# A change to a kernel

A Trainium2 kernel in Tile. Each change is traced through the code before it is run; then its result is given, and at the end why.

## The inputs

From the reference program:

~~~python
D_MODEL = 1024
BATCH = 1
SEQ = 256
DEPTH = 1
GRID_W = 64
CTX_LEN = 256
EPS = 1e-6
S5_WIDTH = D_MODEL // 2
S5_GROUP = 16
S5_GROUPS = S5_WIDTH // S5_GROUP
S5_STATE = 64
GDN_HEADS = 4
GDN_DK = 128
GDN_DV = 128
GDN_QK = GDN_HEADS * GDN_DK
GDN_V = GDN_HEADS * GDN_DV
GDN_CONV_CH = 2 * GDN_QK + GDN_V
CONV_K = 5
CHUNK = 64
N_EXPERTS = 32
TOP_K = 4
D_EXPERT = D_MODEL
SWIGLU_LIMIT = 7.0
SWIGLU_ALPHA = 1.702
N_BRANCH = 2
IN_SPLITS = (S5_WIDTH, GDN_CONV_CH, GDN_V, 2 * GDN_HEADS, 2 * GDN_HEADS, N_BRANCH * D_MODEL)
IN_COLS = sum(IN_SPLITS)
kernel_name = "hybrid_s5_gdn_moe_prefix_dit_block"
_first_inputs = setup_inputs
_narrow_inputs = setup_inputs
~~~

The reference program's inputs, by name, type and shape:

~~~text
x: float32 [1, 256, 1024]
c: float32 [1, 1024]
ctx: float32 [1, 256, 1024]
c_ctx: float32 [1024]
w_mod: float32 [1, 1024, 6144]
b_mod: float32 [1, 6144]
norm1: float32 [1, 1024]
w_in: float32 [1, 1024, 4624]
s5_lam_re: float32 [1, 2, 32, 64]
s5_lam_im: float32 [1, 2, 32, 64]
s5_log_step: float32 [1, 2, 32]
s5_b_re: float32 [1, 2, 32, 64, 16]
s5_b_im: float32 [1, 2, 32, 64, 16]
s5_c_re: float32 [1, 2, 32, 16, 64]
s5_c_im: float32 [1, 2, 32, 16, 64]
s5_d: float32 [1, 512]
s5_w_glu: float32 [1, 512, 512]
s5_b_glu: float32 [1, 512]
gdn_conv: float32 [1, 5, 1536]
gdn_a_log: float32 [1, 2, 4]
gdn_dt_bias: float32 [1, 2, 4]
gdn_norm: float32 [1, 128]
w_branch_a: float32 [1, 512, 1024]
w_branch_b: float32 [1, 512, 1024]
w_out: float32 [1, 1024, 1024]
norm2: float32 [1, 1024]
w_router: float32 [1, 1024, 32]
b_router: float32 [1, 32]
w_gate_up: float32 [1, 32, 1024, 2048]
b_gate_up: float32 [1, 32, 2048]
w_down: float32 [1, 32, 1024, 1024]
b_down: float32 [1, 32, 1024]
norm_f: float32 [1024]
~~~

## The kernel

This version passes the check below. Parts that the changes do not touch are left out, as marked.

~~~python
import math
from contextlib import ExitStack, contextmanager
import concourse.bass as bass
import concourse.tile as tile
from concourse import mybir
F32 = mybir.dt.float32
F32R = mybir.dt.float32r
I32 = mybir.dt.int32
U32 = mybir.dt.uint32
AF = mybir.ActivationFunctionType
OP = mybir.AluOpType
PSUM = bass.MemoryType.PSUM
DRAM = bass.MemoryType.DRAM
D = 1024
# ... lines 15 to 18 left out
def dram(ap, off, dims):
    return bass.AP(tensor=ap.tensor, offset=ap.offset + off, ap=dims)
class Kern:
    def __init__(self, tc, I, out):
        self.tc, self.nc, self.I, self.out = tc, tc.nc, I, out
# ... lines 24 to 26 left out
            self.con = es.enter_context(tc.tile_pool(name="con", bufs=1))
            self.dr = es.enter_context(tc.tile_pool(name="dr", bufs=1, space=DRAM))
            self.ps = es.enter_context(tc.tile_pool(name="ps", bufs=2, space=PSUM))
            self.consts()
            self.wk = es.enter_context(tc.tile_pool(name="wk", bufs=1))
# ... lines 32 to 34 left out
    TAGS = dict(s1=(1024, 2), s5=(512, 4), p5=(512, 3), g1=(1024, 2), g5=(512, 3), c2=(256, 4), rw=(544, 2), cs=(4, 3),
                sg=(256, 1), sd=(128, 1), kq=(1024, 1))
    REGS = ("H0", "H1", "R0", "R1", "R2", "R3", "U", "XC", "XL", "V", "Q", "PA", "PB", "GA", "K")
    def w(self, shape, name, tag=None, dt=F32):
        if tag is None:
            return self.con.tile(list(shape), dt, name=name)
        size, bufs = self.TAGS[tag]
        n = 1
        for x in shape[1:]:
            n *= x
        assert n <= size, (name, n)
        return self.wk.tile(list(shape), dt, name=name, tag=tag, bufs=bufs)
    def r(self, reg, name):
        assert reg in self.REGS
        return self.wk.tile([128, 2048], F32, name=name, tag="r" + reg, bufs=1)
    LD = 5
    def ld(self, name, dt=F32):
        return self.wk.tile([128, 2048], dt, name=name, tag="ld", bufs=self.LD)
    def pt(self, tag, name="ps"):
        return self.ps.tile([128, 512], F32, name=name, tag=tag, bufs=2)
# ... lines 55 to 68 left out
    def tt(self, out, a, b, op, eng=None):
        (eng or self.nc.vector).tensor_tensor(out, a, b, op=op)
    def act(self, out, in_, func, **kw):
        self.nc.scalar.activation(out, in_, func, **kw)
    def consts(self):
        nc, con, I = self.nc, self.con, self.I
# ... lines 75 to 87 left out
            nc.gpsimd.affine_select(self.st[s], self.ones[s, :64], pattern=[[-sg, 64]], compare_op=OP.is_gt,
                                    fill=0.0, base=0, channel_multiplier=sg)
        self.up = con.tile([128, 128], F32, name="up")
        nc.gpsimd.affine_select(self.up, self.ones, pattern=[[1, 128]], compare_op=OP.is_gt,
                                fill=0.0, base=0, channel_multiplier=-1)
        self.eye = con.tile([128, 16], F32, name="eye")
        nc.vector.tensor_copy(self.eye, self.ident[:, 0:16])
        for cg in range(1, 4):
# ... lines 96 to 109 stand in the diff
        self.tr(p[:, :128], rows, self.ident)
        nc.vector.tensor_copy(self.cols[:, r0:r0 + r], p[:, :r])
    VECS = [("c", 8), ("c_ctx", 8), ("norm1", 8), ("gdn_conv", 60), ("gdn_norm", 1)]
# ... lines 113 to 121 stand in the diff
    def front(self):
# ... lines 123 to 137 stand in the diff
        for x in self.ORDER.split():
            n, _, times = x.partition("*")
            n, _, pr = n.partition("@")
            for _ in range(int(times or 1)):
                p0 = tc.cur_priority
                if pr:
                    tc.cur_priority = p0 + int(pr)
                self.rank = tc.cur_priority
                if n in step:
                    next(step[n])()
                else:
                    getattr(self, n)()
                if pr:
                    tc.cur_priority = p0
        self.rank = None
        assert not any([list(x) for x in step.values()])
# ... lines 154 to 163 stand in the diff
        nc.gpsimd.memset(self.sc, 0.0)
        c0 = self.col["c"]
# ... lines 166 to 172 stand in the diff
                    ps.append(self.pt("o"))
                if (j, b) == ((0, 0) if nb == 1 else (4, 1)):
                    bm = self.w([128, 512], "modrow", tag)
                    nc.gpsimd.memset(bm, 0.0)
                    for x in range(2):
# ... lines 178 to 184 stand in the diff
                    self.mm(p[32 * q:32 * q + 32], self.sc[:, j, 1 - b:33 - b], t[:, 512 * q:512 * q + 512],
                            start=(j == 0 and b == 0), stop=last, tile_position=(0, 32 * q))
                if last:
                    self.modrow = bm
                    self.tt(bm, bm, p, OP.add)
                    if nb == 2:
                        self.modd = self.dr.tile([2, 4, 512], F32, name="modd")
                        for x in range(2):
# ... lines 193 to 203 stand in the diff
            self.tr(p[:, 128 * b:128 * b + 128], self.modrow[:, 128 * b:128 * b + 128], self.ident)
        v = p.rearrange("p (b q r) -> p q b r", q=4, r=32)
        self.hsh = self.con.tile([128, 2, 8], F32, name="hsh")
        self.ha = self.con.tile([128, 2, 8], F32, name="ha")
        n1 = self.col["norm1"]
        for wh in range(2):
            nc.vector.tensor_copy(self.hsh[:, wh].rearrange("p (q b) -> p q b", b=4), v[:, 0:2, :, wh])
            nc.vector.scalar_tensor_tensor(
# ... lines 212 to 216 left out
    def modvecs(self):
        nc = self.nc
        v = [[self.w([128, 512], nm, tag) for _ in range(2)]
             for nm, tag in (("gt1", "s5"), ("sh2", "s5"), ("a2", "p5"), ("n2", "g5"))]
        for h in range(2):
            for i in range(3):
                nc.scalar.dma_start(v[i][h], dram(self.modd, i * D + 512 * h, [[0, 128], [1, 512]]))
            nc.scalar.dma_start(v[3][h], dram(self.I["norm2"], 512 * h, [[0, 128], [1, 512]]))
            nc.vector.scalar_tensor_tensor(v[2][h], v[2][h], 1.0, v[3][h], op0=OP.add, op1=OP.mult)
        self.gt1, self.sh2, self.a2 = v[:3]
    def load_x(self):
# ... lines 228 to 236 stand in the diff
        for t, a, b, off in ((0, 0, 128, 64), (1, 0, 64, 192), (1, 64, 128, 0)):
            x, v = dram(ap, off * D, [[D, b - a], [1, D]]), tile(t, a, b)
            eng.dma_start(v, x) if load else eng.dma_start(x, v)
    def load_h(self):
# ... lines 241 to 247 stand in the diff
        rs = self.w([128, 4], "rs")
        self.rstd(rs, ss, 1.0 / D)
# ... lines 250 to 257 stand in the diff
        for j in range(8):
            p = self.pt("pg"[j % 2])
            for t in range(4):
                self.tr(p[:, 128 * t:128 * t + 128], xn[t // 2][:, t % 2, 128 * j:128 * j + 128],
# ... lines 262 to 267 stand in the diff
                for s, w in ((C, 1), (L, 0)):
                    a, b = self.ha[:, w, j:j + 1], self.hsh[:, w, j:j + 1]
                    self.act(hhj[:, s].bitcast(F32R), x[:, s], AF.Identity, scale=a, bias=b)
# ... lines 271 to 279 stand in the diff
            v, u = (x[i].rearrange("p (j t) -> p j t", j=4) for x in (h, hi))
            self.act(v[:, :, :256].bitcast(F32R), u[:, :, 256:], AF.Copy)
        self.hx2 = self.hl
    def rstd(self, out, ss, scale):
        G = self.nc.gpsimd
        G.tensor_scalar(out, ss, scale, EPS, op0=OP.mult, op1=OP.add)
        self.tt(out, out, self.mhalf[:, :out.shape[-1]], OP.pow, G)
    def rs2(self, out, ss):
        self.nc.vector.scalar_tensor_tensor(out, ss[:, 0:1], EPS, ss[:, 1:2], op0=OP.add, op1=OP.add)
        self.tt(out, out, self.mhalf[:, :1], OP.pow, self.nc.gpsimd)
# ... lines 290 to 305 stand in the diff
        self.tt(outr, outr, tmp, OP.subtract, eng)
        self.tt(outi, ar, bi, OP.mult, eng)
        self.tt(tmp, ai, br, OP.mult, eng)
        self.tt(outi, outi, tmp, OP.add, eng)
    def s5_prep(self):
        nc, wk = self.nc, self.wk
        V = nc.vector
        L = self.L
        k_ = [0]
        def new():
            k_[0] += 1
            return L[:, k_[0] - 1]
# ... lines 318 to 325 left out
        V.tensor_scalar(k, k, 12582912.0, None, op0=OP.add)
# ... lines 327 to 353 left out
        PW = self.r("R3", "PW")[:, :576].rearrange("p (c s g) -> p c s g", c=2, s=9)
        tmp = self.w([128, 4, 32], "pwt", "c2")
# ... lines 356 to 359 left out
        for n in (1, 2, 4):
            x = slice(1, 1 + n)
            o = slice(1 + n, 1 + 2 * n)
            br = PW[:, 0, n:n + 1].to_broadcast([128, n, 32])
            bi = PW[:, 1, n:n + 1].to_broadcast([128, n, 32])
            self.cmul(PW[:, 0, o], PW[:, 1, o], PW[:, 0, x], PW[:, 1, x], br, bi, tmp[:, :n])
# ... lines 366 to 380 left out
        self.cmul(self.BB[:, :, 0], self.BB[:, :, 1], self.raw[:, 0], self.raw[:, 1], frb, fib,
                  self.w([128, 32, 16], "bbt", "s5"))
        self.PD = PD
    def s5_C(self):
        nc = self.nc
        CC = [self.w([128, 32, 16], "CC", "s5") for _ in range(3)]
        for t, i, x in zip(CC, (2, 2, 3), (1.0, -1.0, -1.0)):
            self.act(t, self.raw[:, i], AF.Copy, scale=x)
        self.CC, self.R = CC, {}
# ... lines 390 to 396 stand in the diff
        CC = self.CC
        s0 = 0 if d == 0 else 1
        rr, ri = (self.r(x, f"R{d}") for x in reg)
        vr = rr.rearrange("p (g j c) -> p g j c", g=16, j=8)
        vi = ri.rearrange("p (g j c) -> p g j c", g=16, j=8)
        for hb in range(4):
            t4 = self.w([128, 4, 8, 16], "rtmp", "g5")
            eng = self.eng(self.ENG_R, 4 * d + hb)
            h = slice(4 * hb, 4 * hb + 4)
            gh = slice(16 * d + 4 * hb, 16 * d + 4 * hb + 4)
            self.tt(vr[:, h], self.bc(CC[0][:, gh]), self.pw(d, 0, s0, hb), OP.mult, eng)
            self.tt(t4, self.bc(CC[2][:, gh]), self.pw(d, 1, s0, hb), OP.mult, eng)
            self.tt(vr[:, h], vr[:, h], t4, OP.add, eng)
            self.tt(vi[:, h], self.bc(CC[2][:, gh]), self.pw(d, 0, s0, hb), OP.mult, eng)
            self.tt(t4, self.bc(CC[1][:, gh]), self.pw(d, 1, s0, hb), OP.mult, eng)
            self.tt(vi[:, h], vi[:, h], t4, OP.add, eng)
        self.R[d, 0] = rr.rearrange("p (g k) -> p g k", g=16)
# ... lines 414 to 420 stand in the diff
        for cg in range(4):
            gm = (cg % 2) * 2 + cg // 2
            nc.sync.dma_start(dsk[32 * cg:32 * cg + 16], dram(self.I["s5_d"], gm * 16, [[1, 16], [64, 8]]),
                              allow_slow_non_contiguous=True)
        kd = self.dr.tile([32, 4, 8, 240], F32, name="kd")
        for b in range(2):
            for d in range(2):
                q = self.pt("s")
# ... lines 429 to 439 left out
                k0 = KS[b][:, :, 112:128]
                if d == 0:
                    self.act(KS[b][:, :, 112:240], qv, AF.Copy)
# ... lines 443 to 446 left out
                else:
                    self.act(KS[b][:, :, 0:112], qv[:, :, 0:112], AF.Copy)
                    self.tt(k0, k0, qv[:, :, 112:128], OP.add)
            nc.scalar.dma_start(kd[:, :, 4 * b:4 * b + 4].rearrange("h c s k -> c h (s k)"), KS[b].rearrange("p s k -> p (s k)"))
# ... lines 451 to 456 left out
    def s5_P(self, d):
        nc = self.nc
        s0 = 1 if d == 0 else 0
        dst = [self.r(x, f"P{d}").rearrange("p (g n) -> p g n", g=16) for x in (("PA", "PB") if d == 0 else ("R2", "V"))]
        for hb in range(4):
            gh = slice(16 * d + 4 * hb, 16 * d + 4 * hb + 4)
            v = [self.w([128, 4, 8, 16], f"pt{i}", "s5") for i in range(3)]
            self.cmul(v[0], v[1], self.bc(self.BB[:, gh, 0]), self.bc(self.BB[:, gh, 1]),
                      self.pw(d, 0, s0, hb), self.pw(d, 1, s0, hb), v[2], self.eng(self.ENG_P, 4 * d + hb))
            for c in range(2):
                q = self.pt("s")
                for i in range(4):
                    self.tr(q[:, 128 * i:128 * i + 128], v[c][:, i].rearrange("p j c -> p (j c)"),
                                        self.ident)
                self.act(dst[c][:, 4 * hb:4 * hb + 4], q.rearrange("p (g n) -> p g n", g=4), AF.Copy)
# ... lines 472 to 479 stand in the diff
    def split(self, hi, lo, x):
        self.act(hi, x, AF.Copy)
# ... lines 482 to 489 stand in the diff
        left = {n: iter([c + x // 2 if x % 2 == 0 else None for x in range(b)]) for n, (c, b) in self.W_IN.items()}
        for x in self.ORDER.split():
            n, _, times = x.partition("*")
            n = n.partition("@")[0]
            for _ in range(int(times or 1)):
                for c in [next(left[n], None)] if n in left else []:
                    if c is not None:
                        yield c
    def win_load(self):
        c = next(self.wins, None)
        if c is not None:
            t = self.ld("win")
            self.nc.sync.dma_start(t, dram(self.I["w_in"], c * 128 * 2048, [[2048, 128], [1, 2048]]))
            self.winq.append((c, t.rearrange("p (x j c) -> p x j c", x=2, j=8)))
        return c is not None
    def win(self, n, b):
# ... lines 506 to 510 left out
        w = self.ld("wsp", F32R).rearrange("p (x j c) -> p x j c", x=2, j=8)
# ... lines 512 to 514 left out
    def three(self, w, out):
        wh, wl = w
        prod = [(a[j], b[j]) for js in (range(4), range(4, 8)) for a, b in ((wh, self.hh), (wl, self.hh), (wh, self.hl))
                for j in js]
        for i, (a, b) in enumerate(prod):
# ... lines 520 to 533 left out
    def proj_u(self):
# ... lines 535 to 537 left out
        def step(b):
            if b == 0:
                ut.append(self.r("XL", "ut").rearrange("p (b j c) -> p b j c", b=4, j=8))
            if b < 4:
                p = self.proj_cm("u", b)
                self.act(ut[0][:, b], p.rearrange("p (c j) -> p j c", j=8), AF.Copy)
                nc.scalar.dma_start(us[b], ut[0][:, b])
                return
            self.U = self.r("U", "U").rearrange("p (g c) -> p g c", g=32)
            for j in range(8):
# ... lines 548 to 556 stand in the diff
            for q in range(4):
                j = 2 * q + i
                self.mm(p[32 * q:32 * q + 32], w[:, j], h[j].bitcast(F32), start=(n == 0), stop=(n == 3),
                        tile_position=(0, 32 * q))
        self.baT = self.w([128, 512], "baT", "g5")
        self.act(self.baT, p, AF.Copy)
    def conv(self, nm, c0, dst, h):
        nc = self.nc
        cw = self.col["gdn_conv"]
        rows = slice(4, 8) if nm == "q" else slice(0, 8)
        nr = rows.stop - rows.start
        rt = self.raws[h % 2]
        if nm == "q":
            a, b = (x.rearrange("p (r t) -> p r t", t=64) for x in self.proj_lat("q", h))
            self.act(rt[:, rows, 2:66], a, AF.Copy)
            self.tt(rt[:, rows, 2:66], rt[:, rows, 2:66], b, OP.add)
        else:
            pv = self.proj_cm(nm, h).rearrange("p (r t) -> p r t", t=64)
            self.act(rt[:, rows, 2:66], pv, AF.Copy)
# ... lines 576 to 578 left out
        acc = self.w([128, 8, 64], "cacc", "p5")
        for k in range(5):
            sc = self.cols[:, cw + k * 12 + blk:cw + k * 12 + blk + 1]
            if k == 0:
                self.act(acc[:, rows], rt[:, rows, 0:64], AF.Copy, scale=sc)
            else:
                nc.vector.scalar_tensor_tensor(acc[:, rows], rt[:, rows, k:k + 64], sc, acc[:, rows],
                                               op0=OP.mult, op1=OP.add)
        th = self.w([128, 8, 64], "cth", "p5")
        self.act(th[:, rows], acc[:, rows], AF.Tanh, scale=0.5)
        nc.vector.scalar_tensor_tensor(dst[h].rearrange("p (r t) -> p r t", t=64), th[:, rows], 1.0,
                                       acc[:, rows], op0=OP.add, op1=OP.mult)
    def l2(self, nm, dst, n):
        nt = n // 128
        pc = self.pt("g")
        for h in range(4):
            sq = self.w([128, 512], "sq", "p5")
# ... lines 596 to 598 left out
        rn = self.w([128, 16], "rn" + nm)[:, :4 * nt]
        self.nc.vector.tensor_scalar(rn, pc[:, :4 * nt], 4 * EPS, None, op0=OP.add)
        self.tt(rn, rn, self.mhalf[:, :4 * nt], OP.pow, self.nc.gpsimd)
        for h in range(4):
# ... lines 603 to 606 left out
            if nm == "q":
# ... lines 608 to 610 left out
    def proj_k(self):
        self.raws = [self.w([128, 8, 68], f"raw{i}", "rw") for i in range(2)]
        for t in self.raws:
            self.nc.gpsimd.memset(t, 0.0)
        def step(h):
            if h == 0:
                k = self.r("K", "kT")
# ... lines 618 to 620 left out
    def l2k(self):
        self.l2("k", self.kT, 512)
    def l2q(self):
# ... lines 624 to 638 left out
    def gate(self):
        def step(h):
            x, y = self.proj_lat("gate", h)
            gx, th = (self.w([128, 256], n, "p5") for n in ("gx", "gth"))
# ... lines 643 to 647 left out
    def br(self):
        self.gs, self.gsr = [], []
        def step(b):
            if b % 8 == 0:
                g = self.r(("PA", "PB")[b // 8], "gs").rearrange("p (b t) -> p b t", b=8)
                self.gsr.append(g)
                self.gs += [g[:, i] for i in range(8)]
            x, y = self.proj_lat("br", b)
# ... lines 656 to 659 left out
    def branch_a(self):
        nc, I = self.nc, self.I
        wa = []
        def step(b):
            if b == 0:
                for x in ("H0", "H1"):
                    t = self.r(x, "wa")
                    wa.extend([t[:, :D], t[:, D:]])
                for q in range(4):
                    gm = (q % 2) * 2 + q // 2
                    nc.sync.dma_start(wa[q], dram(I["w_branch_a"], gm * 16 * D, [[64 * D, 8], [D, 16], [1, D]]))
# ... lines 671 to 676 left out
    def s5_in0(self):
        self.s5_in(0, self.P[0])
    def s5_in1(self):
        self.s5_in(1, self.P[1])
    def s5_in(self, d, P):
        if d == 0:
            self.XC = self.r("Q", "XC").rearrange("p (s d c g) -> p s d c g", d=2, c=2, g=16)
            self.XL = self.r("XL", "XL").rearrange("p (s d c g) -> p s d c g", d=2, c=2, g=16)
        XC, XL = self.XC, self.XL
        for c in range(2):
            for hb in range(2):
                p = self.pt("s")
                for s in range(8):
                    g2 = 8 * hb + s
                    for par in range(2):
                        self.mm(p[64 * par:64 * par + 64, 64 * s:64 * s + 64],
                                P[c][:, g2, 64 * par:64 * par + 64], self.U[:, 2 * g2 + par],
# ... lines 694 to 697 left out
                if d == 0:
                    self.act(XL[:, 1:32, d, c, g], pv[:, 32:63], AF.Copy)
                    self.act(XL[:, 0:1, d, c, g], pv[:, 63:64], AF.Copy)
                else:
                    self.act(XL[:, 0:31, d, c, g], pv[:, 33:64], AF.Copy)
                    self.act(XL[:, 31:32, d, c, g], pv[:, 32:33], AF.Copy)
    def s5_scan(self):
        nc, wk = self.nc, self.wk
        XC, XL = self.XC, self.XL
# ... lines 707 to 728 left out
        ENG[0].tensor_copy(XL[:, 24, 0], XC[:, 31, 0])
        ENG[1].tensor_copy(XL[:, 23, 1], XC[:, 0, 1])
    def s5_steps(self):
        G = self.nc.gpsimd
        XL = self.XL
        A8 = self.A8.rearrange("p c n (d g) -> p c n d g", d=2)
        u1, u2 = (self.w([128, 2, 2, 16], f"scu{i}") for i in range(2))
        def at(s0, s1):
            s0, s1 = (s0 - 8) % 32, (s1 - 8) % 32
            v = XL[:, 0]
# ... lines 739 to 750 left out
    def s5_out(self):
        nc, wk, I = self.nc, self.wk, self.I
        z = self.w([128, 8, 8, 16], "z", "s1")
        for b in range(2):
            p = self.pt("s")
            for sl in range(4):
                slot = 4 * b + sl
                for cg in range(4):
                    g = 4 * slot + (cg % 2) * 2 + cg // 2
                    o = p[32 * cg:32 * cg + 32, 128 * sl:128 * sl + 128]
                    self.mm(o, self.U[:, g, 32:64], self.T[cg // 2][:, 8 * (cg % 2) + slot],
                            start=(sl == 0), stop=False, skip_group_check=True, tile_position=(0, 32 * cg))
            for sl in range(4):
                slot = 4 * b + sl
                for d in range(2):
                    for c in range(2):
                        for cg in range(4):
# ... lines 768 to 770 left out
                            self.mm(o, self.XL[r, :, d, c, g2], self.R[d, c][r, g2],
# ... lines 772 to 775 left out
    def s5_glu(self):
        nc, I, z = self.nc, self.I, self.z
# ... lines 778 to 785 left out
        wg = self.ld("wglu").rearrange("p (q c) -> p q c", q=4)
        wg = [wg[:, q] for q in range(4)]
        bg = self.w([128, 4], "bg")
        for q in range(4):
            gm = (q % 2) * 2 + q // 2
            nc.sync.dma_start(wg[q], dram(I["s5_w_glu"], gm * 16 * 512, [[64 * 512, 8], [512, 16], [1, 512]]))
            nc.sync.dma_start(bg[:, q:q + 1], dram(I["s5_b_glu"], gm * 16, [[64, 8], [1, 16], [1, 1]]),
# ... lines 793 to 805 left out
        for hf in range(2):
            p = self.pt("p")
            for q2 in range(2):
                for t in range(2):
                    self.tr(p[:, 256 * q2 + 128 * t:256 * q2 + 128 * t + 128],
                                        gl[t][:, 2 * hf + q2].rearrange("p s c -> p (s c)"), self.ident)
            for q2 in range(2):
                q = 2 * hf + q2
# ... lines 814 to 816 left out
    def gdn_e(self):
        nc, wk, I = self.nc, self.wk, self.I
        V = nc.vector
# ... lines 820 to 833 left out
        for d in range(2):
# ... lines 835 to 837 left out
            nc.sync.dma_start(al[s, 0], dram(I["gdn_a_log"], 4 * d, [[0, 64], [1, 4]]))
            nc.sync.dma_start(al[s, 1], dram(I["gdn_dt_bias"], 4 * d, [[0, 64], [1, 4]]))
        V.tensor_scalar(beta, braw, -87.0, None, op0=OP.max)
        self.act(beta, beta, AF.Exp, scale=-1.0)
        V.tensor_scalar(beta, beta, 1.0, None, op0=OP.add)
# ... lines 843 to 851 left out
        V.tensor_scalar(t2, t1, 2.0, None, op0=OP.add)
# ... lines 853 to 858 left out
        V.scalar_tensor_tensor(t3, t3, 1.0, t1, op0=OP.add, op1=OP.mult)
        V.tensor_scalar(t0, t0, 0.0, None, op0=OP.max)
        V.scalar_tensor_tensor(t0, t3, 2.0, t0, op0=OP.mult, op1=OP.add)
# ... lines 862 to 877 left out
        A = self.r("R3", "A").rearrange("p (x j) -> p x j", j=64)
        stb = self.st[:, None, :].to_broadcast([128, 8, 64])
        for h in range(4):
            G = self.eng(self.ENG_E, h)
# ... lines 882 to 893 left out
    def gdn_a(self):
        nc, V, A = self.nc, self.nc.vector, self.gd[0]
# ... lines 896 to 906 left out
        for d in range(2):
            for b in range(2):
                s = slice(64 * d + 32 * b, 64 * d + 32 * b + 32)
                c = slice(32 * b, 32 * b + 32)
                src = A[s, :, c]
                if d == 1:
                    V.transpose(At[s], src)
                    src = At[s]
                nc.scalar.dma_start(ad[d, b].rearrange("x i j -> i x j"), src)
        M = self.w([128, 32, 32], "M", "g1")
# ... lines 917 to 924 stand in the diff
            self.tt(tv, M[:, j + 1:, j:j + 1].to_broadcast([128, ni, ncol]),
                    Y[:, j:j + 1, :ncol].to_broadcast([128, ni, ncol]), OP.mult)
            self.tt(Y[:, j + 1:, :ncol], Y[:, j + 1:, :ncol], tv, OP.subtract)
        yd = self.dr.tile([2, 2, 32, 32, 32], F32, name="yd")
        nc.scalar.dma_start(yd.rearrange("d b x i j -> (d b x) i j"), Y)
        self.yd = yd
    def gdn_b0(self):
        nc = self.nc
        V, G = nc.vector, nc.gpsimd
        A, beta, g, eg, ekd, beg, dl = self.gd
        V.tensor_scalar(beta, beta, 0.5, None, op0=OP.mult)
        self.vb = vb = [self.r(x, "vb").rearrange("p (x h v) -> p x h v", x=4, h=4) for x in ("R2", "XC")]
        self.kd = kd = [self.r(x, "kd").rearrange("p (x v) -> p x v", v=128) for x in ("XL", "U")]
        self.nW = kb = [self.r(x, "nW").rearrange("p (x v) -> p x v", v=128) for x in ("R0", "R1")]
        def tokmaj(src, h, x0, tag):
            p = self.pt(tag)
            for i in range(4):
                a, b = (64 * self.seat(x) for x in (x0 + i, (x0 + i + 1) % 8))
                o = slice(128 * i, 128 * i + 128)
                if b == a + 64:
                    self.tr(p[:, o], src[h][:, a:a + 128], self.ident)
                else:
                    self.mm(p[:64, o], src[h][:, a:a + 64], self.ident, start=True, stop=True)
                    self.mm(p[64:, o], src[h][:, b:b + 64], self.ident, start=True, stop=True)
            return p.rearrange("p (x v) -> p x v", v=128)
        for h in range(4):
            for xh in range(2):
                x0, hx = 4 * xh, slice(8 * (h % 2) + 4 * xh, 8 * (h % 2) + 4 * xh + 4)
# ... lines 953 to 955 left out
                self.tt(kb[h // 2][:, hx], p, sc4(beg), OP.mult)
                self.tt(kd[h // 2][:, hx], p, sc4(ekd), OP.mult)
# ... lines 958 to 964 left out
        for hb in range(2):
            D = self.w([128, 2, 4, 64], "D", "g5")
            W = self.w([128, 2, 4, 64], "W2", "g5")
            for d in range(2):
                e = lat(eg, d, hb)
                for a, b in ((slice(0, 3), slice(1, 4)), (slice(3, 4), slice(0, 1))):
                    self.tt(D[H[d], :, a], e[:, :, b], self.ident[H[d], None, None, H[d]].to_broadcast([64, 2, b.stop - b.start, 64]),
                            OP.mult, G)
                self.tt(W[H[d]], lat(g, d, hb), bc(self.le[H[d]]), OP.mult, G)
            for d in range(2):
                p = self.pt("g")
                self.mm(p, self.ones[H[d]], flat(D[H[d]]), start=True, stop=True)
# ... lines 977 to 992 left out
    def gdn_b1(self):
        nc = self.nc
        V, G = nc.vector, nc.gpsimd
# ... lines 996 to 1004 left out
        Y = (Yt, Yb)
        M1 = [self.w([128, 16, 32], "M1", "s5") for _ in range(2)]
        LH = ((slice(0, 32), slice(32, 64)), (slice(96, 128), slice(64, 96)))
        for grp in range(2):
            p = self.pt("g")
            for d, (rl, rh) in enumerate(LH):
                for x in range(16):
                    hc = 16 * grp + x
                    self.mm(p[rl, 32 * x:32 * x + 32], A[rh, hc, 32 * d:32 * d + 32], Y[d][rh, hc], start=True, stop=True)
            for d, (rl, rh) in enumerate(LH):
# ... lines 1015 to 1021 stand in the diff
            p = self.pt("g")
            for d, (rl, rh) in enumerate(LH):
                G.memset(X[rh, :, rl], 0.0)
                for x in range(16):
                    self.mm(p[rl, 32 * x:32 * x + 32], Y[1 - d][rl, 16 * grp + x], M1[grp][rl, x], start=True, stop=True)
                self.act(X[rl, :, rh], p[rl].rearrange("p (x j) -> p x j", j=32), AF.Copy)
                for r in (rl, rh):
                    V.tensor_copy(X[r, :, r], Y[d][r, 16 * grp:16 * grp + 16])
        slot = lambda h, x: XB[h // 2][:, 8 * (h % 2) + x]
# ... lines 1031 to 1045 left out
        tc, nc, V = self.tc, self.nc, self.nc.vector
# ... lines 1047 to 1102 left out
    def gdn_norm(self, t, po):
        nc, V = self.nc, self.nc.vector
        ss = self.w([128, 4], f"oss{t}")
        rs = self.w([128, 4], f"ors{t}")
        jk = self.w([128, 128], "ojk", "p5")
# ... lines 1108 to 1110 left out
        on = self.w([128, 4, 128], "on", "g5")
# ... lines 1112 to 1118 left out
    def branch_b(self):
        self.wb = wb = [t[:, x:x + D] for t in (self.r("GA", "wb"), self.r("R3", "wb")) for x in (0, D)]
        for q in range(4):
            self.nc.sync.dma_start(wb[q], dram(self.I["w_branch_b"], q * 128 * D, [[D, 128], [1, D]]))
    def branch_b_half(self, t):
        V, ts = self.nc.vector, slice(128 * t, 128 * t + 128)
# ... lines 1125 to 1133 left out
    def merge(self):
        nc, wk, I = self.nc, self.wk, self.I
        V = nc.vector
# ... lines 1137 to 1141 left out
        for j in range(0, 8, 2):
            t = self.ld(f"wo{j}").rearrange("p (j c) -> p j c", j=2)
            nc.sync.dma_start(t, dram(I["w_out"], j * 128 * D, [[D, 128], [128 * D, 2], [1, D]]))
# ... lines 1145 to 1147 left out
        xt = [self.w([128, D], "xt2", "s1") for t in range(2)]
        self.rows(nc.scalar, lambda t, a, b: xt[t][a:b], I["x"], True)
        self.modvecs()
        self.x1 = self.r("H0", "x1").rearrange("p (a d) -> p a d", a=2)
        self.h2 = self.r("H1", "h2").rearrange("p (a d) -> p a d", a=2)
        ss = self.w([128, 2, 2], "ss2")
        rs = self.w([128, 2], "rs2")
        junk = self.w([128, 512], "junk2", "g5")
        half = [slice(512 * hf, 512 * hf + 512) for hf in range(2)]
        ps = [[self.pt(tag) for _ in range(2)] for tag in "gp"]
        self.route_prep()
        for t, js in self.WOUT:
            for hf in range(2):
                for j in js:
                    self.mm(ps[t][hf], mT[j][:, 128 * t:128 * t + 128], wo[j][:, 512 * hf:512 * hf + 512],
                            start=(j == 0), stop=(j == 7))
        x1T = self.r("PB", "x1T").rearrange("p (j t) -> p j t", j=8)
        pl = self.pt("s")
        self.lg = self.w([128, 2, NE], "lg", "c2")
        for t in range(2):
            for hf, c in enumerate(half):
                V.scalar_tensor_tensor(self.x1[:, t, c], ps[t][hf], 0.5, self.gt1[hf], op0=OP.mult, op1=OP.mult)
                self.tt(self.x1[:, t, c], self.x1[:, t, c], xt[t][:, c], OP.add)
                self.act(junk, self.x1[:, t, c], AF.Square, scale=1.0 / 32, accum_out=ss[:, t, hf:hf + 1])
                p = self.pt("o")
                js = slice(4 * hf, 4 * hf + 4)
                for x in range(4):
                    self.tr(p[:, 128 * x:128 * x + 128], self.x1[:, t, 512 * hf + 128 * x:512 * hf + 128 * x + 128], self.ident)
                self.act(x1T[:, js, 128 * t:128 * t + 128], p.rearrange("p (j t) -> p j t", j=4), AF.Copy)
                for j in range(4 * hf, 4 * hf + 4):
# ... lines 1178 to 1180 left out
            for hf, c in enumerate(half):
                self.tt(self.h2[:, t, c], self.x1[:, t, c], self.a2[hf], OP.mult, (2 * t + hf) in self.HPOOL and nc.gpsimd or None)
                V.scalar_tensor_tensor(self.h2[:, t, c], self.h2[:, t, c], rs[:, t:t + 1], self.sh2[hf], op0=OP.mult, op1=OP.add)
    def route_prep(self):
        nc, I, V = self.nc, self.I, self.nc.vector
        rows = self.w([128, 128], "rrows", "c2")
        nc.gpsimd.memset(rows, 0.0)
        nc.scalar.dma_start(rows[:16], dram(self.modd, D, [[128, 16], [1, 128]]))
        nc.scalar.dma_start(rows[16:24], dram(I["norm2"], 0, [[128, 8], [1, 128]]))
        wr = self.w([128, 8, NE], "wr", "c2")
        nc.scalar.dma_start(wr, dram(I["w_router"], 0, [[NE, 128], [128 * NE, 8], [1, NE]]))
        self.lc = self.w([128, NE], "lc")
        nc.scalar.dma_start(self.lc, dram(I["b_router"], 0, [[0, 128], [1, NE]]))
        p = self.pt("s")
        self.tr(p[:, :128], rows, self.ident)
# ... lines 1196 to 1198 left out
        self.wra = self.w([128, 8, NE], "wra", "c2")
# ... lines 1200 to 1204 left out
    WREG = ("K", "XL", "XC", "R2", "U", "R0", "R1", "V", "Q", "R3", "GA") + ("ld",) * 5 + ("PA", "s1", "PB")
# ... lines 1206 to 1210 left out
    def moe_stream(self):
        I = self.I
        self.nw, self.wq = 0, []
        gu = lambda e, j: dram(I["w_gate_up"], (e * D + j * 128) * 2048, [[2048, 128], [1, 2048]])
        dn = lambda e, f: dram(I["w_down"], (e * D + 512 * (f // 2) + 2 * (f % 2)) * D, [[4 * D, 128], [1, 2 * D]])
        src = [gu(0, j) for j in range(8)]
        n = self.AHEAD
        for e in range(NE):
            a = [gu(e + 1, j) for j in range(8)] if e + 1 < NE else []
            src += a[:n] + [dn(e, f) for f in range(4)] + a[n:]
        self.wsrc = iter(src)
    def wtile(self):
        rg = self.WREG[self.nw % len(self.WREG)]
        self.nw += 1
        if rg == "s1":
            return [self.w([128, D], "w", rg) for _ in range(2)]
        return [self.ld("w") if rg == "ld" else self.r(rg, "w")]
    def wload(self, src):
        w = self.wtile()
        if len(w) == 1:
            if self.nw == 12 * NE:
                for f in range(2):
                    self.nc.sync.dma_start(w[0][:, f * D:f * D + D], src[:, f * D:f * D + D])
            else:
                self.nc.sync.dma_start(w[0] if len(src.shape) == 2 else w[0].rearrange("p (f c) -> p f c", f=2), src)
            return lambda i: w[0][:, 512 * i:512 * i + 512]
        for h in range(2):
            self.nc.sync.dma_start(w[h], src[:, 1024 * h:1024 * h + 1024] if len(src.shape) == 2 else src[:, h])
# ... lines 1239 to 1245 left out
    def moe(self):
        tc, nc, I = self.tc, self.nc, self.I
        V = nc.vector
# ... lines 1249 to 1255 left out
        bt = [self.w([128, n], nm, "g1", F32R) for n, nm in ((1024, "bias"), (576, "biad"))]
        bias = [bt[0][:, :512], bt[0][:, 512:], bt[1][:, :512]]
        for i, (nm, r) in enumerate((("b_gate_up", 0), ("b_gate_up", 64), ("b_down", 0))):
            t = self.w([128, 512], "braw", "s5")
            for h in range(2):
                nc.scalar.dma_start(t[64 * h:64 * h + 64], dram(I[nm], 512 * r, [[512, 64], [1, 512]]))
# ... lines 1262 to 1266 left out
        for h in range(2):
            nc.scalar.dma_start(self.gt2[64 * h:64 * h + 64], dram(self.modd, 3 * D + 512 * h, [[0, 64], [1, 512]]))
# ... lines 1269 to 1282 left out
        oh, wo = (self.w([128, 2, 4, NE], n, "c2") for n in ("ohk", "ohw"))
        ek = lambda x: x.rearrange("p t k e -> p t e k")
        for t in range(2):
# ... lines 1286 to 1290 left out
            V.tensor_reduce(msk[:, t], ek(oh)[:, t], op=OP.add, axis=mybir.AxisListType.X)
# ... lines 1292 to 1299 left out
        V.tensor_reduce(es_, ew, op=OP.add, axis=mybir.AxisListType.X)
        V.reciprocal(es_, es_)
        self.tt(ew, ew, es_[:, :, None].to_broadcast([128, 2, 4]), OP.mult)
        for t in range(2):
            self.tt(wo[:, t], oh[:, t], ew[:, t, :, None].to_broadcast([128, 4, NE]), OP.mult)
            V.tensor_reduce(cmb[:, t], ek(wo)[:, t], op=OP.add, axis=mybir.AxisListType.X)
# ... lines 1306 to 1310 left out
        def expert(e):
            keep = None
            if e == NE - 1:
                left = (12 * NE - 1 - self.WREG.index("GA")) % len(self.WREG)
                while self.nw < 12 * NE - left:
                    self.moe_load()
                keep = self.r("GA", "keep")
                self.nf = self.r("R3", "nf")
                nc.scalar.dma_start(self.nf[:, :D], dram(I["norm_f"], 0, [[0, 128], [1, D]]))
# ... lines 1320 to 1346 left out
        for t in (1, 0):
# ... lines 1348 to 1351 left out
            for h in range(2):
                c = slice(512 * h, 512 * h + 512)
                V.scalar_tensor_tensor(y[:, t, c], y[:, t, c], rs[:, t:t + 1], self.nf[:, c], op0=OP.mult, op1=OP.mult)
                for a, b, r in (((0, 128, 64),), ((0, 64, 192), (64, 128, 0)))[t]:
                    (nc.sync, nc.scalar)[h].dma_start(dram(self.out, r * D + 512 * h, [[D, b - a], [1, 512]]), y[a:b, t, c])
    def gather(self, x, pos, cw, io64, keep=None, first=False):
        nc = self.nc
        oh = self.w([128, 2, 2, CAP], "oh", "c2")
# ... lines 1360 to 1362 left out
        xT = self.w([128, 8, CAP], "xT", "p5")
# ... lines 1364 to 1391 left out
        ST = self.w([128, 256], "ST", "c2", F32R) if keep is None else keep[:, :256].bitcast(F32R)
# ... lines 1393 to 1398 left out
    def overflow(self, pos, cmb, cnt, io64):
        tc, nc, I = self.tc, self.nc, self.I
        V = nc.vector
        assert not self.wq
        self.WREG = [r for r in self.WREG if r not in ("GA", "R3")]
# ... lines 1404 to 1407 left out
        V.tensor_reduce(cm, cnt[0:1], op=OP.max, axis=mybir.AxisListType.X)
        V.tensor_copy(cmi, cm)
        most = nc.values_load(cmi, min_val=0, max_val=256)
        with tc.If(most > CAP):
# ... lines 1412 to 1414 left out
            pc = self.w([128, NE, 4], "pc", "c2")
# ... lines 1416 to 1419 left out
            row = self.w([4, 4 * CAP], "row", "c2")
            V.tensor_copy(row.rearrange("p (n s) -> p n s", s=CAP), self.ident[:4, :4, None].to_broadcast([4, 4, CAP]))
            with tc.For_i(0, NE, 1) as e:
# ... lines 1423 to 1425 left out
                for b in range(1, 256 // CAP):
                    with tc.If(ce > CAP * b):
                        pe = self.w([128, 4], "pe", "c2")
                        nc.sync.dma_start(pe, pcd[bass.ds(e, 1)].rearrange("o p k -> (o p) k"))
                        V.tensor_scalar(pe[:, 0:2], pe[:, 0:2], float(-CAP * b), None, op0=OP.add)
                        brow = self.w([4, 512], "brow", "p5")
# ... lines 1432 to 1444 left out
class Expert:
# ... lines 1446 to 1461 left out
    def swiglu(self):
        k, V, pz = self.k, self.k.nc.vector, self.pz
        gt = k.w([128, 512], "gt", "s5")
        sg = k.w([128, 512], "sgm2", "p5")
        self.ut = ut = k.w([128, 512], "ut2", "s5")
        V.tensor_scalar(gt, pz[0], 7.0, None, op0=OP.min)
        k.act(sg, gt, AF.Sigmoid, scale=1.702)
        V.tensor_scalar(ut, pz[1], 7.0, -7.0, op0=OP.min, op1=OP.max)
        V.scalar_tensor_tensor(ut, ut, 1.0, gt, op0=OP.add, op1=OP.mult)
        k.tt(ut, ut, sg, OP.mult)
    def down(self):
# ... lines 1473 to 1481 left out
        for fb in range(4):
            w = self.wdn(fb)
            for f2 in range(2):
                hf, x = fb // 2, 2 * (fb % 2) + f2
                for dh, r in enumerate(self.HALF):
                    k.mm(pd[r], aT[:, x, 64 * hf:64 * hf + 64], w(2 * f2 + dh), start=False, stop=(fb == 3 and f2 == 1))
    def weigh(self):
        k, V = self.k, self.k.nc.vector
        od = k.w([128, 512], "od", "s5")
        V.scalar_tensor_tensor(od, self.pd, self.cs, k.gt2, op0=OP.mult, op1=OP.mult)
# ... lines 1492 to 1497 left out
    def scatter(self):
        k = self.k
        oh, ol = self.od
        for t in (1, 0):
            ps = [k.pt("s"), k.pt("s")]
            for o, last in ((oh, False), (ol, True)):
                for dh, r in enumerate(self.HALF):
# ... lines 1505 to 1508 left out
_INS = ['x', 'c', 'ctx', 'c_ctx', 'w_mod', 'b_mod', 'norm1', 'w_in', 's5_lam_re', 's5_lam_im', 's5_log_step',
        's5_b_re', 's5_b_im', 's5_c_re', 's5_c_im', 's5_d', 's5_w_glu', 's5_b_glu', 'gdn_conv', 'gdn_a_log',
# ... lines 1511 to 1516 left out
LAYOUT = dict(
    w_in=lay_w_in,
    s5_lam_re=lambda np, a: a.reshape(32, 128).T,
    s5_lam_im=lambda np, a: a.reshape(32, 128).T,
    s5_log_step=lambda np, a: a.reshape(32, 2).T,
    s5_b_re=lambda np, a: a.reshape(32, 128, 16).transpose(1, 0, 2),
    s5_b_im=lambda np, a: a.reshape(32, 128, 16).transpose(1, 0, 2),
    s5_c_re=lambda np, a: a.reshape(32, 2, 16, 64).transpose(1, 3, 0, 2).reshape(128, 32, 16),
    s5_c_im=lambda np, a: a.reshape(32, 2, 16, 64).transpose(1, 3, 0, 2).reshape(128, 32, 16),
# ... lines 1526 to 1542 left out
~~~

## The check

Each version is built for the chip and then run in the instruction-level simulator with its race detector on. The run must end, and the outputs must be finite and agree with the reference within bounds. A version can fail by a data race, a semaphore race, a deadlock, NaN or inf, wrong values, a read of memory that it has not written, or a refusal by the build. The simulator fills memory that was never written with NaN and refuses most reads of bytes that still belong to an earlier tile. Tile gives a tile its slot at its first write; tiles of one tag take their slots in the order in which the code first writes them, while other ready work may be reordered; a deadlock over slots is found when the kernel is built.

## Change 1, to the kernel above

~~~diff
--- before.py
+++ after.py
@@ -96,14 +96,14 @@
             self.tt(self.eye, self.eye, self.ident[:, 32 * cg:32 * cg + 16], OP.add)
         self.mhalf = con.tile([128, 16], F32, name="mhalf")
         nc.gpsimd.memset(self.mhalf, -0.5)
-    def smalls(self, src):
+    def smalls(self, src, eng):
         nc, I = self.nc, self.I
         rows = self.w([128, 128], "rows", "s5")
         nc.gpsimd.memset(rows, 0.0)
         r0 = sum(k for n, k in self.VECS[:self.VECS.index(src[0])])
         r = 0
         for n, k in src:
-            nc.sync.dma_start(rows[r:r + k], dram(I[n], 0, [[128, k], [1, 128]]))
+            eng.dma_start(rows[r:r + k], dram(I[n], 0, [[128, k], [1, 128]]))
             self.col[n] = r0 + r
             r += k
         p = self.pt("p")
@@ -113,9 +113,9 @@
     def smalls0(self):
         self.col = {}
         self.cols = self.con.tile([128, 128], F32, name="cols")
-        self.smalls(self.VECS[:2])
+        self.smalls(self.VECS[:2], self.nc.sync)
     def smalls1(self):
-        self.smalls(self.VECS[2:])
+        self.smalls(self.VECS[2:], self.nc.scalar)
         r = self.col["gdn_norm"]
         self.gnh = self.w([128, 1], "gnh")
         self.nc.vector.tensor_scalar(self.gnh, self.cols[:, r:r + 1], 0.5, None, op0=OP.mult)
@@ -123,15 +123,21 @@
         tc, nc = self.tc, self.nc
         self.smalls0()
         self.load_x()
-        self.load_h()
+        self.s5_load()
+        self.smalls1()
         self.mod1()
         self.wins, self.winq, self.pair = self.win_order(), [], {}
+        self.ba_load()
         for _ in range(self.WIN0):
             self.win_load()
-        self.s5_loadc()
+        self.load_h()
+        self.mod1_end()
         self.modulate()
         self.s5_prep()
-        self.P = [self.s5_P(0), self.s5_P(1)]
+        self.P = [None, self.s5_P(1)]
+        self.P[0] = self.s5_P(0)
+        self.s5_C()
+        self.s5_R0()
         step = dict(
             k=self.proj_k(), u=self.proj_u(), v=self.proj_v(), q=self.proj_q(), gate=self.gate(),
             mod=self.mod2(), br=self.br(), ba=self.branch_a())
@@ -154,10 +160,10 @@
         self.gdn_scan()
         tc.cur_priority += 5000
         self.merge()
-    ENG_P, ENG_R, ENG_E = "GVGGVVVV", "GGGGGGGG", "VVGV"
-    ORDER = """proj_ba u*5 mod*2 gdn_e k mod k mod k mod k mod s5_C s5_in0 s5_in1 s5_R0 s5_scan l2k gdn_a
-        v mod v mod v mod v mod lat_only s5_steps s5_R1 q mod q mod q mod q mod l2q s5_K s5_T mod*2 gate*4
-        br@3000*8 s5_out gdn_b0 br@3000*8 gdn_b1 s5_glu@500 ba@500*8"""
+    ENG_P, ENG_R, ENG_E = "GVGVVGVV", "GGGGGGGG", "VVVV"
+    ORDER = """proj_ba u*5 mod*2 gdn_e k mod k mod k mod k mod s5_in0 s5_in1 s5_scan l2k gdn_a s5_R1 s5_steps
+        v mod v mod v mod v mod lat_only s5_K s5_T q mod q mod q mod q mod l2q mod*2 s5_out gdn_b0
+        gate@1000*4 br@3000*16 gdn_b1 s5_glu@500 ba@500*8"""
     def mod1(self):
         nc, I, wk = self.nc, self.I, self.wk
         self.sc = self.con.tile([128, 8, 34], F32, name="sc")
@@ -166,7 +172,7 @@
         self.act(self.sc[:, :, 1], self.cols[:, c0:c0 + 8], AF.Silu)
         self.act(self.sc[:, :, 2], self.cols[:, c0 + 8:c0 + 16], AF.Silu)
         w = I["w_mod"]
-        def run(cb, nb, tag):
+        def run(cb, nb, tag, regs=()):
             ps = []
             def step(j, b):
                 if not ps:
@@ -178,7 +184,7 @@
                         nc.scalar.dma_start(bm[x::32], dram(I["b_mod"], cb + 2048 * (x if nb == 2 else 0), [[512, 4], [1, 512]]))
                     ps.append(bm)
                 p, bm = ps[0], ps[-1]
-                t = self.ld("wm")
+                t = self.r(regs[j], "wm") if j < len(regs) else self.ld("wm")
                 nc.sync.dma_start(t, dram(w, j * 128 * 6144 + cb + b * 2048, [[6144, 128], [1, 2048]]))
                 last = j == 7 and b == nb - 1
                 for q in range(4):
@@ -193,11 +199,10 @@
                             nc.scalar.dma_start(self.modd[x], bm[x::32])
             return (lambda j=j, b=b: step(j, b) for b in range(nb) for j in range(8))
         self.mod_run = run
-        for j, f in enumerate(run(0, 1, "p5")):
+        for f in run(0, 1, "p5", ("R0", "R1", "H0", "H1", "GA")):
             f()
-            if j == self.S5L:
-                self.s5_load()
-                self.smalls1()
+    def mod1_end(self):
+        nc = self.nc
         nc.gpsimd.memset(self.sc[:, :, 2], 0.0)
         p = self.pt("o")
         for b in range(4):
@@ -228,9 +233,9 @@
         nc, I = self.nc, self.I
         self.xt = self.r("V", "xt").rearrange("p (a d) -> p a d", a=2)
         self.ct = self.r("K", "ct").rearrange("p (a d) -> p a d", a=2)
-        self.rows(nc.sync, lambda t, a, b: self.xt[a:b, t], I["x"], True)
+        self.rows(nc.scalar, lambda t, a, b: self.xt[a:b, t], I["x"], True)
         for a in range(2):
-            nc.sync.dma_start(self.ct[:, a], dram(I["ctx"], 128 * D * a, [[D, 128], [1, D]]))
+            nc.scalar.dma_start(self.ct[:, a], dram(I["ctx"], 128 * D * a, [[D, 128], [1, D]]))
     def seat(self, c):
         return c if c < 4 else 4 + (c - 5) % 4
     def rows(self, eng, tile, ap, load):
@@ -241,7 +246,7 @@
         nc, I = self.nc, self.I
         ct = self.ct
         ss = self.w([128, 4], "ss")
-        junk = self.r("H0", "junk")[:, :D]
+        junk = self.r("XL", "junk")[:, :D]
         src = [ct[:, 0], ct[:, 1], self.xt[:, 0], self.xt[:, 1]]
         for t in range(4):
             self.act(junk, src[t], AF.Square, accum_out=ss[:, t:t + 1])
@@ -250,8 +255,6 @@
         xn = [self.r(n, "xn").rearrange("p (a d) -> p a d", a=2) for n in ("U", "XC")]
         for t in range(4):
             nc.vector.tensor_scalar(xn[t // 2][:, t % 2], src[t], rs[:, t:t + 1], None, op0=OP.mult)
-        h = [self.r("H0", "h0"), self.r("H1", "h1")]
-        hi = [self.r("R0", "hh0"), self.r("R1", "hh1")]
         part = lambda t, j: t[j // 4].rearrange("p (j t) -> p j t", j=4)[:, j % 4]
         C, L = slice(0, 256), slice(256, 512)
         raw = [self.r("PA", "hraw0"), self.r("PB", "hraw1")]
@@ -262,6 +265,11 @@
                                     self.ident)
             self.act(part(raw, j), p, AF.Copy)
         def modulate():
+            h = [self.r("H0", "h0"), self.r("H1", "h1")]
+            hi = [self.r("R0", "hh0"), self.r("R1", "hh1")]
+            self.hx = h, hi
+            self.hl = [part(h, j).bitcast(F32R) for j in range(8)]
+            self.hh = [part(hi, j).bitcast(F32R) for j in range(8)]
             for j in range(8):
                 x, hj, hhj = part(raw, j), part(h, j).bitcast(F32R), part(hi, j)
                 f = self.w([128, 512], "hfull", "p5")
@@ -271,9 +279,6 @@
                     (nc.gpsimd if [j, w] in self.HMP else nc.vector).tensor_scalar(f[:, s], x[:, s], a, b, op0=OP.mult, op1=OP.add)
                 self.tt(hj, f, hhj, OP.subtract, nc.gpsimd if j in self.HSP else None)
         self.modulate = modulate
-        self.hx = h, hi
-        self.hl = [part(h, j).bitcast(F32R) for j in range(8)]
-        self.hh = [part(hi, j).bitcast(F32R) for j in range(8)]
     def lat_only(self):
         h, hi = self.hx
         for i in range(2):
@@ -290,16 +295,13 @@
     def s5_load(self):
         nc, I, wk = self.nc, self.I, self.wk
         self.L = self.r("R2", "L")[:, :768].rearrange("p (a b) -> p a b", b=32)
-        nc.sync.dma_start(self.L[:, 0], dram(I["s5_lam_re"], 0, [[32, 128], [1, 32]]))
-        nc.sync.dma_start(self.L[:, 1], dram(I["s5_lam_im"], 0, [[32, 128], [1, 32]]))
+        nc.scalar.dma_start(self.L[:, 0], dram(I["s5_lam_re"], 0, [[32, 128], [1, 32]]))
+        nc.scalar.dma_start(self.L[:, 1], dram(I["s5_lam_im"], 0, [[32, 128], [1, 32]]))
         for a in range(2):
-            nc.sync.dma_start(self.L[64 * a:64 * a + 64, 2], dram(I["s5_log_step"], 32 * a, [[0, 64], [1, 32]]))
+            nc.scalar.dma_start(self.L[64 * a:64 * a + 64, 2], dram(I["s5_log_step"], 32 * a, [[0, 64], [1, 32]]))
         self.raw = self.r("Q", "s5raw").rearrange("p (i x c) -> p i x c", i=4, c=16)
-        for i, nm in enumerate(("s5_b_re", "s5_b_im")):
-            nc.sync.dma_start(self.raw[:, i], dram(I[nm], 0, [[512, 128], [1, 512]]))
-    def s5_loadc(self):
-        for i, nm in enumerate(("s5_c_re", "s5_c_im")):
-            self.nc.sync.dma_start(self.raw[:, 2 + i], dram(self.I[nm], 0, [[512, 128], [1, 512]]))
+        for i, nm in enumerate(("s5_b_re", "s5_b_im", "s5_c_re", "s5_c_im")):
+            nc.scalar.dma_start(self.raw[:, i], dram(I[nm], 0, [[512, 128], [1, 512]]))
     def cmul(self, outr, outi, ar, ai, br, bi, tmp, eng=None):
         self.tt(outr, ar, br, OP.mult, eng)
         self.tt(tmp, ai, bi, OP.mult, eng)
@@ -390,7 +392,7 @@
     def s5_R0(self):
         self.s5_R(0, ("XC", "GA"))
     def s5_R1(self):
-        self.s5_R(1, ("R0", "R1"))
+        self.s5_R(1, ("PB", "R2"))
     def eng(self, who, i):
         return self.nc.vector if who[i] == "V" else self.nc.gpsimd
     def s5_R(self, d, reg):
@@ -414,7 +416,7 @@
         self.R[d, 1] = ri.rearrange("p (g k) -> p g k", g=16)
     def s5_K(self):
         nc, V = self.nc, self.nc.vector
-        KS = self.r("PB", "KS")
+        KS = self.r("R0", "KS")
         KS = [KS[:, 960 * b:960 * b + 960].rearrange("p (s k) -> p s k", s=4) for b in range(2)]
         dsk = self.w([128, 8], "dsk")
         V.memset(dsk, 0.0)
@@ -472,8 +474,8 @@
         return dst
     def s5_T(self):
         nc, kd = self.nc, self.kd_dram
-        self.T = [self.r(x, "T").rearrange("p (g k) -> p g k", g=16) for x in ("PB", "R2")]
-        for hf, eng in ((0, nc.sync), (1, nc.scalar)):
+        self.T = [self.r(x, "T").rearrange("p (g k) -> p g k", g=16) for x in ("R0", "R1")]
+        for hf, eng in ((0, nc.scalar), (1, nc.scalar)):
             for j in range(8):
                 eng.dma_start(self.T[hf][16 * (7 - j):16 * (7 - j) + 16],
                               dram(kd, 3840 * hf + 16 * (7 - j), [[7680, 16], [240, 16], [1, 128]]))
@@ -482,8 +484,7 @@
         self.tt(lo, x, hi.bitcast(F32), OP.subtract)
     W_IN = dict(u=(0, 4), q=(2, 4), k=(4, 4), v=(6, 4), gate=(8, 4), br=(10, 16))
     LOOK = 1
-    S5L = 1
-    WIN0 = 0
+    WIN0 = 2
     HMP = [[2, 0]]
     HSP = [0, 1, 2, 5, 7]
     def win_order(self):
@@ -548,9 +549,11 @@
                 jj = 7 - j
                 nc.scalar.dma_start(self.U[16 * jj:16 * jj + 16], dram(us, j * 64, [[512, 16], [8192, 32], [1, 64]]))
         return (lambda b=b: step(b) for b in range(5))
+    def ba_load(self):
+        w = self.wba = self.w([128, 8, 32], "wba", "c2")
+        self.nc.sync.dma_start(w.rearrange("p j c -> p (j c)"), dram(self.I["w_in"], 18 * 128 * 2048, [[256, 128], [1, 256]]))
     def proj_ba(self):
-        w = self.w([128, 8, 32], "wba", "c2")
-        self.nc.sync.dma_start(w.rearrange("p j c -> p (j c)"), dram(self.I["w_in"], 18 * 128 * 2048, [[256, 128], [1, 256]]))
+        w = self.wba
         p = self.pt("p")
         prod = [(h, i) for h in (self.hh, self.hl) for i in range(2)]
         for n, (h, i) in enumerate(prod):
@@ -917,8 +920,8 @@
         nc.scalar.dma_start(M, ad.rearrange("d b x i j -> (d b x) i j"))
         Y = self.w([128, 32, 32], "Y", "g1")
         tm = self.w([128, 256], "fst", "c2")
-        nc.gpsimd.memset(Y, 0.0)
-        nc.gpsimd.memset(Y.rearrange("p i j -> p (i j)")[:, ::33], 1.0)
+        V.memset(Y, 0.0)
+        V.memset(Y.rearrange("p i j -> p (i j)")[:, ::33], 1.0)
         for j in range(31):
             ni, ncol = 31 - j, j + 1
             tv = tm[:, :ni * ncol].rearrange("p (i c) -> p i c", c=ncol)
@@ -1015,7 +1018,7 @@
                 self.act(M1[grp][rl], p[rl].rearrange("p (x j) -> p x j", j=32), AF.Copy, scale=-1.0)
         XB = []
         for grp in range(2):
-            X = self.r(("GA", "R3")[grp], "XB").rearrange("p (x i) -> p x i", i=128)
+            X = self.r(("GA", "K")[grp], "XB").rearrange("p (x i) -> p x i", i=128)
             XB.append(X)
             G.memset(X[:64, :, 64:], 0.0)
             G.memset(X[64:, :, :64], 0.0)
~~~

### Trace

1. Hunks in order.
- `smalls` takes an engine; `smalls0` uses sync, `smalls1` uses scalar. Buffers are `rows` (tag s5) and `cols`.
- `front`: `s5_load` and `smalls1` precede `mod1`. `ba_load` and two `win_load` calls come next, then `load_h`, `mod1_end`, `modulate`, `s5_prep`, P1, P0, `s5_C`, `s5_R0`.
- `ENG_*` strings change. `ORDER` is rearranged, with gate and all of br after `gdn_b0`.
- `run` gains `regs`, so the first five wm tiles sit in R0, R1, H0, H1, GA. The tail of `mod1` becomes `mod1_end`.
- `load_x` uses the scalar queue, and junk moves from H0 to XL. The h and hi tiles are created inside `modulate`.
- `s5_load` absorbs `s5_loadc`, on the scalar queue.
- R1 goes to PB and R2, KS to R0, T to R0 and R1. XB's second half goes to K.
- `S5L` is dropped and `WIN0 = 2`. The wba load is split off. The memsets of Y move to Vector.

2. Names. `self.S5L` and `s5_loadc` are each removed together with their only printed uses. `mod1_end` uses `nc` (rebound), `self.sc`, `self.modrow`, `self.col["norm1"]` and `self.con`. `modrow` is set at `if last`, reached at j=7, b=0 for `nb=1`. `col["norm1"]` comes from `smalls1`, now before `mod1`. `self.hh` and `self.hl` are set in `modulate()`, which runs before `proj_k()` and the other projections are built. Lines 212 to 216 are hidden; the visible part needs no other local of the old `mod1`.

3. Step counts, since `front` asserts that every generator is empty. mod: 2 + 4 + 4 + 4 + 2 = 16 = 2·8. u 5, k 4, v 4, q 4, gate 4, br 16, ba 8. `gate@1000*4` splits on `*` into `gate@1000` and 4, then on `@`; `win_order` strips `@` as well. Counts agree.

4. Do the wm tiles in R0, R1, H0, H1, GA get in the way? j=0..4 take the registers and j=5,6,7 take ld. Each tile is read by its own four matmuls only. The next writers are hi (R0, R1) and h (H0, H1) in `modulate`, and the imaginary part of R0 (GA) in `s5_R0`, all later in code. The PE matmuls wait on nothing those writers produce, so there is no cycle. All tags are [128, 2048], the shape of wm. For `mod2`, `regs=()` gives `j < 0` false, so ld as before.

5. The ld ring: three wm tiles, then two win tiles, exactly `LD = 5`. Must a sixth wait on something that needs it? The sixth is a wsp or a further win in `proj_u` or a `mod2` wm; the three wm slots free as `mod1`'s matmuls retire, and those need only `sc` and their loads. `win`'s body is hidden; two preloaded blocks match the order `win_order` yields.

6. Front registers. V holds xt, K holds ct, R2 holds L, Q holds raw. junk goes to XL, whose next tile is ut in `proj_u`. xn is in U and XC, hraw in PA and PB. `s5_P(1)` writes R2 and V: L's printed reads are in `s5_prep`, before it, and xt's are in `load_h`. `s5_P(0)` writes PA and PB after `modulate` read hraw. `s5_R0` writes XC after xn's transposes, and GA after wm 4. `s5_C` reads `raw[:, 2]` and `raw[:, 3]`, which `s5_load` now fills for i=0..3; Q is retaken by the `s5_in` XC tile later. Consistent.

7. modrow of `mod1` sits in p5 (3 slots) until `mod1_end`. The next p5 request is hfull in `modulate`, later. PSUM tag "o" has two buffers: the accumulator, then the transposes. The accumulator is released at `self.tt(bm, bm, p, OP.add)`. `sc[:, :, 2]` is zeroed after the matmuls that read columns 1 to 32, an ordinary write after read that Tile tracks.

8. CC occupies three of four s5 slots from `s5_C` to `s5_R1`, now also across `proj_ba`, u, `gdn_e` and k. Does anything there need two s5 slots at once? The printed conv uses p5 and rw, baT uses g5, ut uses XL. modrow of `mod2` appears at step (4,1), the 13th mod step: 2 + 4 (k) + 4 (v) leave it in the q part, after `s5_R1`. `gdn_e`'s temporaries at lines 820 to 833 and 882 to 893 are hidden. This remains the largest open point, and nothing printed shows a second tile. The three pt tiles of `s5_P` are freed before CC.

9. wba holds one of four c2 slots through `s5_prep`, whose printed c2 user is a single pwt. `proj_ba` reads `self.wba`, set in `ba_load`. Room remains in what is printed.

10. Does `s5_R0` or `s5_R1` still find its power table? PW lives in R3, which `gdn_e` retakes for A. Before the change both R calls came after `gdn_e`, so `pw` reads storage other than R3; now they come earlier still. R1 goes to PB and R2: those held P0's and P1's components, last read in `s5_in0` and `s5_in1`, both before `s5_R1`. Order holds.

11. R0 and R1 hold hh until `lat_only`. `lat_only` copies hi's latent half into h and sets `self.hx2 = self.hl`. KS in R0 comes in `s5_K`, straight after `lat_only`; T in R0 and R1 follows KS's dump to `kd`. The v steps reading `self.hh` precede `lat_only`. `s5_out` reads T, R, U and XL, then `gdn_b0` writes vb (R2, XC), kd (XL, U) and nW (R0, R1). Every retaking follows in code.

12. br now runs wholly after `s5_out`, so gs in PB follows R1's last read there, and gs in PA follows P0. gate after `gdn_b0` reads h in H0 and H1, which `branch_a` takes only after br. When gate stood before `s5_out`, the registers were full apart from PA, so its output rests in PA, in a tile already held there, or outside them.

13. XB's second half in K: is kT still needed? `gdn_b0` reads kT through `tokmaj`, before `gdn_b1`. Lines 977 to 992 and 1031 to 1102 are hidden; a read of kT in the scan that depends on XB would give a slot cycle. `WREG` lists K first, which fits a register freed early. A in R3 stays untouched until `branch_b`.

14. Engines. DMAs move from sync to scalar, both HWDGE as the Trainium skill's DMA page states, and no transposing DMA is involved. ENG letters only move SBUF `tensor_tensor` work between Vector and GpSimd; P's PSUM evacuation stays on ScalarE. `ENG_E` moves one head off GpSimd, onto the engine that already ran the other three. `V.memset(Y...)` twice, then Vector reads: same-engine order is not completion, but Tile inserts the waits.

15. Weighing. No printed line yields a fault. Open are a slot deadlock by s5 in `gdn_e` or by K after `gdn_b0`, both behind hidden lines. The riskiest new access is XB in K; in print, `tokmaj(src, h, ...)` is in `gdn_b0`, before `gdn_b1`. The forecast is a pass.

Verdict before the run: it passes the check (chance of passing: 83 in 100).

### Result

The version passed the check. It also gave the right result on a Trainium2 chip.

## Why change 1 passed

A near version deadlocked:

~~~text
DeadlockException: Deadlock detected!
Tile pt2_425 (needed by I-427, InstTensorTensor from kernel.py::70) is waiting for a slot of tag 's5' of pool 'wk' (bufs=4); all of that tag's slots are held by CC_415, CC_416, CC_417, pt0_423.
Tile XB_3250 (needed by I-3251, InstMemset from kernel.py::1023) is waiting for a slot of tag 'rGA' of pool 'wk' (bufs=1); all of that tag's slots are held by R0_594.
Tile XB_3294 (needed by I-3295, InstMemset from kernel.py::1023) is waiting for a slot of tag 'rK' of pool 'wk' (bufs=1); all of that tag's slots are held by kT_903.
[cut]
~~~

From that version to this one:

~~~diff
--- before.py
+++ after.py
@@ -135,7 +135,7 @@
         self.modulate()
         self.s5_prep()
-        self.s5_C()
         self.P = [None, self.s5_P(1)]
         self.P[0] = self.s5_P(0)
+        self.s5_C()
         self.s5_R0()
         step = dict(
~~~

The tightest place is tag `s5`, which has four slots (`s5=(512, 4)`). `s5_C` takes three with `CC` and keeps them until `s5_R1` has read them. Each pass of `s5_P` takes three more through `v = [self.w([128, 4, 8, 16], f"pt{i}", "s5") for i in range(3)]`. Three and three do not fit in four.

What keeps this version right is the position of `self.s5_C()`, after `self.P[0] = self.s5_P(0)`. By then the `pt` tiles of both calls come earlier in tag order and can be released without `CC`.

The near version ran `s5_C` before `s5_P(1)`. Its message shows the result: `pt2_425` waits for `s5`, held by `CC_415, CC_416, CC_417, pt0_423`. The `CC` tiles cannot be released, because `s5_R1` comes later and writes PB and R2. R2 is a destination of the `s5_P(1)` that is stuck, and PB one of the `s5_P(0)` behind it. The two `XB` lines are likely consequences: `R0_594` and `kT_903` wait on readers that never run.

The deciding rule, that a tag's tiles take slots in code order, comes from the stated check; the message shows the full tag.

The trace in hindsight. The forecast was right. Step 8's closing sentence, "The three pt tiles of `s5_P` are freed before CC", decided it, though only in passing; the trace took the later `gdn_e` as the main s5 risk and never counted 3 + 3 against 4.

Step 10 concludes more than the printed lines prove: "Before the change both R calls came after `gdn_e`, so `pw` reads storage other than R3". `s5_prep` builds PW in R3 and keeps `self.PD`, but the lines of `pw` and those that make PD are not printed. Tile may run a ready read of PW before A is written, so the old code order alone does not show where `pw` reads.

The pass settles the doubts over s5 in `gdn_e` and kT in K. Steps 3 (hidden bodies), 5 (`win`), 8, 12 (gate's output) and 13 rested partly on left-out lines.

To carry over. When a call that keeps several slots of a tag is moved across calls that take slots of that tag, add held and requested tiles against `bufs`, and check whether the holder's last reader depends on the requester.
